# Two-layer transformer with gated FFNs and mixed dilated, differential and latent attention

A Trainium2 kernel in Tile, and a series of changes to it. Each change is traced through the code, then its result is given.

Each layer runs a gated FFN, a `mix` block with three kinds of attention and a second FFN, with activations held transposed and most matmul operands split into float32r `hi` and `lo` halves; `mm3` multiplies two such pairs in three products. Weights arrive strictly in the order of the `blocks` list: `weight` pops the next block, loaded on the sync queue and split by the scalar and vector engines. In `mix`, 64 units (16 `head_c`, 16 `head_a`, 32 `head_b`) pass through a software pipeline over `i` from -5 to 67, with `front` of unit j at `i` = j - 3 and `turn` at `i` = j. `fill` is advanced a fixed number of times per iteration, and `tick` steps every generator in `running` once at the iteration's end. Tiles come from tagged pools (`slots` 52, `big` 7, `psum` 8), and recorded tile accesses produce the semaphore waits.

## The inputs

The reference program's inputs, by name, type and shape:

~~~text
x: float32 [1, 512, 1024]
positions: int32 [1, 512]
ffn1_norm: float32 [2, 1024]
ffn1_w_gate: float32 [2, 1024, 2816]
ffn1_w_up: float32 [2, 1024, 2816]
ffn1_w_down: float32 [2, 2816, 1024]
mix_norm: float32 [2, 1024]
w_in: float32 [2, 1024, 2208]
mla_q_norm: float32 [2, 384]
mla_w_uq: float32 [2, 384, 768]
mla_kv_norm: float32 [2, 256]
mla_w_ukv: float32 [2, 256, 1024]
diff_lambda_q1: float32 [2, 32]
diff_lambda_k1: float32 [2, 32]
diff_lambda_q2: float32 [2, 32]
diff_lambda_k2: float32 [2, 32]
diff_head_norm: float32 [2, 64]
w_out: float32 [2, 1024, 1024]
ffn2_norm: float32 [2, 1024]
ffn2_w_gate: float32 [2, 1024, 2816]
ffn2_w_up: float32 [2, 1024, 2816]
ffn2_w_down: float32 [2, 2816, 1024]
final_norm: float32 [1024]
~~~

## The kernel

This version passes the check below.

~~~python
import math
from contextlib import ExitStack
from functools import partial
import numpy as np
import concourse.bass as bass
import concourse.tile as tile
from concourse import mybir
F32 = mybir.dt.float32
F32R = mybir.dt.float32r
I32 = mybir.dt.int32
AF = mybir.ActivationFunctionType
ALU = mybir.AluOpType
AX = mybir.AxisListType
P = 128
D = 1024
S = 512
DEPTH = 2
DFF = 2816
KD = D // P
QC = S // P
NJ = DFF // P
HJ = NJ // 2
EPS = 1e-6
A_SLOPE = [2.0 ** -(2 * i + 1) for i in range(4)]
C_SLOPE = [2.0 ** -(2 * i + 2) for i in range(4)]
BIG = 3.0e38
G_F1, G_MIX, G_F2, G_FIN, G_Q, G_KV, G_DH = 0, 16, 32, 48, 56, 62, 66
NG = 68
C_ID, C_BONES, C_ONES, C_INV, C_SGN, C_CSC, C_ASC = 0, 128, 256, 384, 385, 386, 388
NCONST = 390
def slowly(steps, n):
    for _ in steps:
        for _ in range(n):
            yield
def finish(steps):
    while True:
        try:
            next(steps)
        except StopIteration as e:
            return e.value
class Kern:
    def __init__(self, ctx, tc, io, out):
        self.tc = tc
        self.nc = tc.nc
        self.io = io
        self.out = out
        pool = lambda name, bufs, **kw: ctx.enter_context(tc.tile_pool(name=name, bufs=bufs, **kw))
        self.keep = pool("keep", 1)
        self.slots = pool("slots", 52)
        self.big = pool("big", 7)
        self.wraw = pool("wraw", 3)
        self.whi = pool("whi", 3)
        self.wlo = pool("wlo", 3)
        self.small = pool("small", 12)
        self.dram = pool("dram", 1, space=bass.MemoryType.DRAM)
        self.psum = pool("psum", 8, space=bass.MemoryType.PSUM)
        self.n = 0
        self.nd, self.ba = [], [[] for _ in range(4)]
        self.running = []
    def name(self, s):
        self.n += 1
        return f"{s}_{self.n}"
    def slot(self, s, dt=F32, parts=P):
        return self.slots.tile([parts, S], dt, tag="s", name=self.name(s))
    def pair(self, s):
        return self.slot(s + "h", F32R), self.slot(s + "l", F32R)
    def bigt(self, s, shape, dt=F32):
        return self.big.tile(shape, dt, tag="b", name=self.name(s))
    def ps(self, s):
        return self.psum.tile([P, S], F32, tag="ps", name=self.name(s))
    def col(self, s, n=1):
        return self.small.tile([P, n], F32, tag=f"c{n}", name=self.name(s))
    def start(self, steps):
        self.running.append(steps)
    def tick(self):
        for g in list(self.running):
            if next(g, 1):
                self.running.remove(g)
    def ticking(self, steps):
        for _ in steps:
            self.tick()
    def settle(self):
        while self.running:
            self.tick()
    def stream(self, blocks):
        self.blocks = blocks
        self.loaded = {}
        self.halves = {}
        self.nload = self.nsplit = self.nget = 0
        self.advance()
    def advance(self, ahead=1):
        nc = self.nc
        while self.nload < len(self.blocks) and self.nload < self.nget + 3:
            src = self.blocks[self.nload]
            t = self.wraw.tile(list(src.shape), F32, tag="w", name=self.name("wr"))
            nc.sync.dma_start(t, src)
            self.loaded[self.nload] = t
            self.nload += 1
        while self.nsplit < self.nload and self.nsplit < self.nget + 1 + ahead:
            t = self.loaded.pop(self.nsplit)
            hi = self.whi.tile(list(t.shape), F32R, tag="w", name=self.name("wh"))
            lo = self.wlo.tile(list(t.shape), F32R, tag="w", name=self.name("wl"))
            nc.scalar.copy(hi, t)
            nc.vector.tensor_tensor(lo, t, hi.bitcast(F32), ALU.subtract)
            self.halves[self.nsplit] = (hi, lo)
            self.nsplit += 1
    def weight(self, ahead=1):
        self.advance(ahead)
        w = self.halves.pop(self.nget)
        self.nget += 1
        return w
    def mm3(self, ps, a, b, first, last):
        mm = self.nc.tensor.matmul
        mm(ps, a[0], b[0], start=first, stop=False)
        mm(ps, a[0], b[1], start=False, stop=False)
        mm(ps, a[1], b[0], start=False, stop=last)
    class Norm:
        pass
    def norm_chunk(self, nm, src, gain, last):
        nc = self.nc
        if gain is not None:
            hi, lo = self.pair("xg")
            nc.scalar.activation(hi, src, AF.Copy, scale=gain)
        sq = self.slot("sq")
        nc.scalar.activation(sq, src, AF.Square)
        yield
        if gain is not None:
            nc.vector.scalar_tensor_tensor(lo, src, gain, hi.bitcast(F32), ALU.mult, ALU.subtract)
            nm.xg.append((hi, lo))
        if nm.acc is None:
            nm.acc = sq
        else:
            nc.gpsimd.tensor_tensor(nm.acc, nm.acc, sq, ALU.add)
        if last:
            yield
            if gain is None or nm.scale:
                nc.scalar.preload_act_table_set("natural_log_exp_and_others")
            r = yield from self.rstd_steps(nm.acc, self.ones, nm.dim)
            if nm.scale:
                nm.rs = self.slot("rs")
                nc.vector.tensor_scalar(nm.rs, r, nm.scale, None, ALU.mult)
            nm.r = r
    def new_norm(self, dim=D, scale=None):
        nm = Kern.Norm()
        nm.xg, nm.acc, nm.r, nm.rc, nm.dim, nm.scale = [], None, None, None, dim, scale
        return nm
    def rstd_steps(self, acc, ones, dim):
        nc = self.nc
        hi, lo = self.pair("ss")
        nc.scalar.copy(hi, acc)
        yield
        nc.vector.tensor_tensor(lo, acc, hi.bitcast(F32), ALU.subtract)
        yield
        ps = self.ps("ssq")
        nc.tensor.matmul(ps, ones, hi, start=True, stop=False)
        nc.tensor.matmul(ps, ones, lo, start=False, stop=True)
        yield
        v = self.slot("var")
        nc.vector.tensor_scalar(v, ps, 1.0 / dim, EPS, ALU.mult, ALU.add)
        yield
        y = self.slot("y")
        nc.scalar.activation(y, v, AF.Ln)
        nc.scalar.activation(y, y, AF.Exp, scale=-0.5)
        yield
        t = self.slot("nt")
        nc.vector.tensor_tensor(t, y, y, ALU.mult)
        nc.vector.tensor_tensor(t, t, v, ALU.mult)
        nc.vector.tensor_scalar(t, t, -0.5, 1.5, ALU.mult, ALU.add)
        r = self.slot("r")
        nc.vector.tensor_tensor(r, t, y, ALU.mult)
        return r
    def rstd(self, acc, ones, dim):
        return finish(self.rstd_steps(acc, ones, dim))
    def split_steps(self, src, s, scale=None, eng=None):
        hi, lo = self.pair(s)
        nc = self.nc
        if scale is None:
            nc.scalar.copy(hi, src)
            yield
            (eng or nc.vector).tensor_tensor(lo, src, hi.bitcast(F32), ALU.subtract)
        else:
            nc.scalar.activation(hi, src, AF.Copy, scale=scale)
            yield
            nc.vector.scalar_tensor_tensor(lo, src, scale, hi.bitcast(F32), ALU.mult, ALU.subtract)
        return hi, lo
    def rcol_steps(self, nm):
        nc = self.nc
        while nm.r is None:
            yield
        ps = self.ps("rc")
        for t in range(QC):
            nc.tensor.transpose(ps[:, t * P:(t + 1) * P], nm.r[:, t * P:(t + 1) * P], self.ident)
        yield
        c = self.col("rcol", 4)
        nc.vector.tensor_copy(c, ps.rearrange("p (t c) -> p t c", t=QC)[:, :, 0])
        nm.rc = c
    def setup(self):
        nc, io, keep = self.nc, self.io, self.keep
        self.x = []
        self.gains = keep.tile([P, NG], F32, name="gains")
        nc.scalar.dma_start(self.gains, io["gains"])
        for k in range(KD):
            t = self.slot("x")
            nc.scalar.dma_start(t, io["xT"][:, k, :])
            self.x.append(t)
        cst = keep.tile([P, NCONST], F32, name="cst")
        nc.scalar.dma_start(cst, io["consts"])
        self.ident = cst[:, C_ID:C_ID + P]
        self.cst = cst
        rep = keep.tile([P, 256], F32R, name="rep")
        nc.vector.tensor_copy(rep, cst[:, C_BONES:C_BONES + 256])
        self.bones = rep[:, 0:P]
        self.ones = rep[:, P:2 * P]
    def setup_angles(self):
        nc, io, keep = self.nc, self.io, self.keep
        cst = self.cst
        self.posr = keep.tile([P, S], I32, name="posr")
        nc.sync.dma_start(self.posr, io["pos"].partition_broadcast(P))
        self.posc = keep.tile([P, QC], I32, name="posc")
        nc.sync.dma_start(self.posc, io["posc"])
        ang = self.slot("ang")
        nc.vector.tensor_copy(ang, self.posr)
        nc.vector.tensor_scalar(ang, ang, cst[:, C_INV:C_INV + 1], None, ALU.mult)
        kk = self.slot("kk")
        magic = 1.5 * 2.0 ** 23
        nc.vector.tensor_scalar(kk, ang, 1.0 / (2 * math.pi), magic, ALU.mult, ALU.add)
        nc.vector.tensor_scalar(kk, kk, magic, None, ALU.subtract)
        c1 = 6.28125
        c2 = float(np.float32(np.floor((2 * math.pi - c1) * 2.0 ** 21) / 2.0 ** 21))
        c3 = 2 * math.pi - c1 - c2
        for c in (c1, c2, c3):
            nc.vector.scalar_tensor_tensor(ang, kk, -c, ang, ALU.mult, ALU.add)
        lim = 3.1415925
        nc.vector.tensor_scalar(ang, ang, lim, -lim, ALU.min, ALU.max)
        self.sinT = keep.tile([P, S], F32, name="sinT")
        self.cosT = keep.tile([P, S], F32, name="cosT")
        nc.scalar.activation(self.sinT, ang, AF.Sin)
        nc.vector.tensor_scalar(self.sinT, self.sinT, cst[:, C_SGN:C_SGN + 1], None, ALU.mult)
        nc.scalar.activation(kk, ang, AF.Sin, scale=0.5)
        nc.vector.tensor_tensor(kk, kk, kk, ALU.mult)
        nc.vector.tensor_scalar(self.cosT, kk, -2.0, 1.0, ALU.mult, ALU.add)
    def setup_bias(self, q):
        nc = self.nc
        d, f, nd = self.slot("di", I32), self.slot("df"), self.slot("nd")
        nc.gpsimd.tensor_tensor(d, self.posr, self.posc[:, q:q + 1].broadcast_to([P, S]), ALU.subtract)
        yield
        nc.vector.tensor_copy(f, d)
        nc.vector.scalar_tensor_tensor(nd, f, -1.0, f, ALU.mult, ALU.min)
        yield
        t = self.dram.tile([P, S], F32, name=f"nd{q}")
        nc.gpsimd.dma_start(t, nd)
        self.nd.append(t)
        for h in range(4):
            b = self.slot("bi")
            nc.gpsimd.dma_start(b, self.io["lncm"][h, :, q, :])
            yield
            nc.gpsimd.tensor_tensor(b, b, nd, ALU.add)
            t = self.dram.tile([P, S], F32, name=f"ba{h}_{q}")
            nc.gpsimd.dma_start(t, b)
            self.ba[h].append(t)
    def setup_all(self):
        self.setup_angles()
        for q in range(QC):
            yield
            yield from self.setup_bias(q)
    def ffn_blocks(self, l, f):
        out = []
        for h in range(2):
            for j in range(HJ):
                for g in range(2):
                    out.append(self.io["wgu"][l, f, h * HJ + j, :, g])
            for m in range(KD):
                out.append(self.io["wdn"][l, f, h, m, :, 0:6])
                out.append(self.io["wdn"][l, f, h, m, :, 6:11])
        return out
    def product(self, ps, w, rhs, ks, first, last, i0=0):
        for k in ks:
            self.mm3(ps, (w[0][:, k - i0, :], w[1][:, k - i0, :]), rhs[k], k == first, k == last)
            if k % 2:
                self.tick()
    def gate_steps(self, nm, pss, hi, lo):
        nc = self.nc
        while nm.r is None:
            yield
        t = self.slot("t1")
        nc.vector.tensor_tensor(t, pss[0], nm.r, ALU.mult)
        yield
        nc.scalar.activation(t, t, AF.Silu)
        yield
        nc.vector.tensor_tensor(t, pss[1], t, ALU.mult)
        yield
        nc.scalar.copy(hi, t)
        yield
        nc.vector.tensor_tensor(lo, t, hi.bitcast(F32), ALU.subtract)
    def down_steps(self, nm, m, ps, after):
        nc = self.nc
        t = self.slot("dt")
        nc.vector.tensor_tensor(t, ps, nm.rs, ALU.mult)
        nc.vector.tensor_tensor(self.x[m], self.x[m], t, ALU.add)
        yield
        if after:
            yield from after(m)
    def ffn(self, nm, after, task=None):
        for half in range(2):
            hh = [self.bigt("hh", [P, 4, S], F32R) for _ in range(3)]
            hl = [self.bigt("hl", [P, 4, S], F32R) for _ in range(3)]
            h = [(hh[k // 4][:, k % 4, :], hl[k // 4][:, k % 4, :]) for k in range(HJ)]
            for j in range(HJ):
                if j == 1 and task and half == 0:
                    self.start(slowly(task, 6))
                w = [self.weight()]
                pss = [self.ps("gu"), self.ps("gu")]
                self.product(pss[0], w[0], nm.xg, range(KD - 1), 0, KD - 1)
                w.append(self.weight())
                self.product(pss[1], w[1], nm.xg, range(KD - 1), 0, KD - 1)
                for g in range(2):
                    self.product(pss[g], w[g], nm.xg, [KD - 1], 0, KD - 1)
                self.start(self.gate_steps(nm, pss, *h[j]))
            if half == 1:
                nm.xg = None
            for m in range(KD):
                ps = self.ps("dn")
                for c in range(2):
                    w = self.weight()
                    self.product(ps, w, h, range(6 * c, 6 + 5 * c), 0, HJ - 1, 6 * c)
                self.start(self.down_steps(nm, m, ps, after if half == 1 else None))
    def scores(self, q, k, rows, qc):
        ps = self.ps("sc")
        c = slice(qc * P, (qc + 1) * P)
        self.mm3(ps, (q[0][rows, c], q[1][rows, c]), (k[0][rows, :], k[1][rows, :]), True, True)
        return ps
    def biased_max(self, ps, bias, scale):
        p, nm = self.slot("p"), self.col("nm")
        self.nc.vector.tensor_tensor_reduce(p, ps, bias, -scale, BIG, ALU.add, ALU.min, accum_out=nm)
        return p, p, nm, -1.0
    def plain_max(self, ps):
        nm = self.col("nm")
        self.nc.vector.tensor_reduce(nm, ps, AX.X, ALU.max, negate=True)
        return None, ps, nm, 1.0
    def exp(self, e):
        p, src, nm, scale = e
        if p is None:
            p = self.slot("p")
        s = self.col("s")
        self.nc.scalar.activation(p, src, AF.Exp, bias=nm, scale=scale, accum_out=s)
        return p, s
    def new_pt(self):
        return (self.bigt("pth", [P, QC, S], F32R), self.bigt("ptl", [P, QC, S], F32R))
    def turn(self, u, pt):
        nc = self.nc
        ps = self.ps("tr")
        for k in range(QC):
            c = slice(k * P, (k + 1) * P)
            nc.tensor.transpose(ps[:, c], u["p"][:, c], self.ident)
        c = slice(u["qc"] * P, (u["qc"] + 1) * P)
        u["t"] = (pt[0][:, :, c], pt[1][:, :, c], ps.rearrange("p (k c) -> p k c", k=QC))
    def turned_hi(self, u):
        hi, lo, src = u["t"]
        self.nc.scalar.copy(hi, src)
    def turned_lo(self, u):
        hi, lo, src = u["t"]
        self.nc.vector.tensor_tensor(lo, src, hi.bitcast(F32), ALU.subtract)
    def weigh(self, v, par, pt, o, odd, light):
        nc = self.nc
        ps = self.ps("av")
        c = slice(odd * P, (odd + 1) * P)
        for k in range(QC):
            nc.tensor.matmul(ps, v[:, par, k, c], pt[0][:, k, :], start=(k == 0), stop=False)
            nc.tensor.matmul(ps, v[:, par, k, c], pt[1][:, k, :], start=False, stop=(k == QC - 1))
        yield
        mine, other = (slice(64, 128), slice(0, 64)) if odd else (slice(0, 64), slice(64, 128))
        if light:
            t = self.slot("ot")
            nc.scalar.copy(t[mine, :], ps[other, :])
            nc.scalar.copy(o[mine, :], ps[mine, :])
            yield
            nc.gpsimd.tensor_tensor(o[mine, :], t[mine, :], o[mine, :], ALU.add)
        else:
            nc.scalar.copy(o[mine, :], ps[other, :])
            yield
            nc.vector.tensor_tensor(o[mine, :], ps[mine, :], o[mine, :], ALU.add)
        yield
    def put_v(self, v, kc, ps, rc):
        nc = self.nc
        src = ps.rearrange("p (a e c) -> p a e c", e=2, c=64)
        dst = v[:, :, kc, :].rearrange("p a (f c) -> p a f c", f=4)
        hi = dst[:, :, 0:4:3, :]
        lo = dst[:, :, 1:3, :]
        nc.scalar.activation(hi, src, AF.Copy, scale=rc)
        yield
        for e in range(2):
            nc.vector.scalar_tensor_tensor(lo[:, :, e, :], src[:, :, e, :], rc, hi[:, :, e, :].bitcast(F32),
                                           ALU.mult, ALU.subtract)
    def mix_blocks(self, l):
        io = self.io
        out = [io["wf"][l, t] for t in range(9, 13)]
        out += [io["wv"][l, :, 2 * i:2 * i + 2] for i in range(4)]
        out += [io["wf"][l, t] for t in range(4, 9)]
        out += [io["wkpe"][l]]
        out += [io["wf"][l, 0], io["wf"][l, 2], io["wuq"][l, :, 4:6], io["wf"][l, 1], io["wf"][l, 3]]
        out += [io["wkvn"][l], io["wuq"][l, :, 0:2], io["wkvv"][l], io["wuq"][l, :, 2:4]]
        out += [io["wo"][l, m] for m in range(KD)]
        return out
    def project(self, nm, act, cols=P):
        w = self.weight()
        ps = self.ps("pj")
        for k in range(KD):
            self.mm3(ps[0:cols], (w[0][:, k, :], w[1][:, k, :]), nm.xg[k], k == 0, k == KD - 1)
            if k % 2:
                yield
        self.start(self.projected(nm, ps, act, cols))
    def projected(self, nm, ps, act, n):
        while nm.r is None:
            yield
        t = self.slot("pt")
        self.nc.vector.tensor_tensor(t[0:n], ps[0:n], nm.r[0:n], ALU.mult)
        yield
        yield from act(t)
    def rope_steps(self, t, n, s):
        nc = self.nc
        sh = self.slot("rsh")
        nc.vector.stream_shuffle(sh[0:n], t[0:n], list(range(16, 32)) + list(range(16)))
        yield
        nc.gpsimd.tensor_tensor(sh[0:n], sh[0:n], self.sinT[0:n], ALU.mult)
        nc.gpsimd.tensor_tensor(t[0:n], t[0:n], self.cosT[0:n], ALU.mult)
        nc.gpsimd.tensor_tensor(t[0:n], t[0:n], sh[0:n], ALU.add)
        yield
        hi, lo = self.pair(s)
        nc.scalar.copy(hi[0:n], t[0:n])
        yield
        nc.vector.tensor_tensor(lo[0:n], t[0:n], hi[0:n].bitcast(F32), ALU.subtract)
        return hi, lo
    def lam_steps(self, l, res):
        nc = self.nc
        lam_init = 0.8 - 0.6 * math.exp(-0.3 * l)
        lv = self.slot("lv")
        nc.sync.dma_start(lv[:, 0:128], self.io["lams"][l:l + 1, :].partition_broadcast(P))
        yield
        yield
        e = self.col("le", 2)
        lam = self.col("lam", 2)
        junk = self.slot("junk")
        for i in range(2):
            nc.vector.tensor_tensor_reduce(junk[:, 0:32], lv[:, 64 * i:64 * i + 32], lv[:, 64 * i + 32:64 * i + 64],
                                           1.0, 0.0, ALU.mult, ALU.add, accum_out=e[:, i:i + 1])
        yield
        nc.scalar.activation(e, e, AF.Exp)
        yield
        nc.vector.tensor_tensor(lam[:, 0:1], e[:, 1:2], e[:, 0:1], ALU.subtract)
        nc.vector.tensor_scalar(lam[:, 0:1], lam[:, 0:1], lam_init, None, ALU.subtract)
        nc.vector.tensor_scalar(lam[:, 1:2], self.gains[:, G_DH + l:G_DH + l + 1], 1.0 - lam_init, None, ALU.mult)
        res["nlam"], res["gdh"] = lam[:, 0:1], lam[:, 1:2]
    def mix(self, l, nm, after):
        nc, io = self.nc, self.io
        g = self.gains
        bt = {}
        ab, cb = {}, {}
        def keep_split(d, key, scale=None):
            def act(t):
                d[key] = yield from self.split_steps(t, key[0], scale)
            return act
        nq, nkv = self.new_norm(384, 96 ** -0.5), self.new_norm(256)
        def keep_norm(n, base, t, last):
            return lambda x: self.norm_chunk(n, x, g[:, base + t:base + t + 1], last)
        def keep_rope(t):
            bt["krot"] = yield from self.rope_steps(t, 32, "krot")
        self.start(self.rcol_steps(nm))
        for t in range(2):
            self.ticking(self.project(nm, keep_split(cb, ("q", t), self.cst[:, C_CSC + t:C_CSC + t + 1])))
        self.start(self.lam_steps(l, bt))
        for t in range(2):
            self.ticking(self.project(nm, keep_split(cb, ("k", t))))
        va = self.bigt("va", [P, 2, QC, 256], F32R)
        vc = self.bigt("vc", [P, 2, QC, 256], F32R)
        pv = [self.ps("pv") for _ in range(QC)]
        for i in range(4):
            w = self.weight()
            for t in range(QC):
                c = slice(t * P, (t + 1) * P)
                for kk in range(2):
                    k = 2 * i + kk
                    self.mm3(pv[t], (nm.xg[k][0][:, c], nm.xg[k][1][:, c]), (w[0][:, kk, :], w[1][:, kk, :]),
                             k == 0, k == KD - 1)
                if i == 3:
                    self.start(self.put_v(va, t, pv[t][:, 0:256], nm.rc[:, t:t + 1]))
                    self.start(self.put_v(vc, t, pv[t][:, 256:512], nm.rc[:, t:t + 1]))
                self.tick()
        def fill():
            for t in range(3):
                yield from self.project(nm, keep_norm(nq, G_Q + 3 * l, t, t == 2))
            for t in range(2):
                yield from self.project(nm, keep_norm(nkv, G_KV + 2 * l, t, t == 1))
            self.start(self.rcol_steps(nkv))
            yield from self.project(nm, keep_rope, 32)
            for t in range(2):
                yield from self.project(nm, keep_split(ab, ("q", t), self.cst[:, C_ASC + t:C_ASC + t + 1]))
                yield from self.project(nm, keep_split(ab, ("k", t)))
                if t == 0:
                    bt["wr"] = self.weight()
                    for i in range(2):
                        self.start(prep_rope(i))
                        yield
                        yield
            nm.xg = nm.acc = None
            bt["wk"] = self.weight()
            bt["wq", 0] = self.weight(0)
            yield
            self.start(prep_pair(0))
            while bt["i"] < 18:
                yield
            bt["wv"] = self.weight(0)
            yield
            yield
            for t in range(QC):
                self.start(prep_v(t))
                yield
        filler = [fill()]
        mixed = {}
        outs = {}
        def middle(u):
            rs = []
            for p, s in u["e"]:
                ri = self.col("ri")
                nc.vector.reciprocal(ri, s)
                rs.append(ri)
            p = u["p"] = u["e"][0][0]
            if len(rs) == 2:
                nc.vector.tensor_tensor(rs[1], rs[1], bt["nlam"], ALU.mult)
            for (q, s), ri in zip(u["e"], rs):
                nc.gpsimd.tensor_scalar(q, q, ri, 1.0, ALU.mult, ALU.mult)
            if len(rs) == 2:
                nc.gpsimd.tensor_tensor(p, p, u["e"][1][0], ALU.add)
        def head_a(h):
            pr, odd = divmod(h, 2)
            rows = slice(64 * odd, 64 * odd + 64)
            st = {}
            def load(u):
                u["b"] = self.slot("bias")
                nc.sync.dma_start(u["b"], self.ba[h][u["qc"]])
            def front(u):
                u["e"] = [self.biased_max(self.scores(ab["q", pr], ab["k", pr], rows, u["qc"]), u["b"], A_SLOPE[h])]
            def post():
                if not odd:
                    outs["a", pr] = self.slot("oa")
                o = outs["a", pr]
                yield from self.weigh(va, pr, st["pt"], o, odd, True)
                if odd:
                    mixed[pr] = yield from self.split_steps(o, "ma", eng=nc.gpsimd)
            return st, load, front, post
        def head_c(h):
            pr, odd = divmod(h, 2)
            st = {}
            def load(u):
                u["b"] = self.slot("bias")
                nc.sync.dma_start(u["b"], self.nd[u["qc"]])
            def front(u):
                u["e"] = []
                for c in range(2):
                    rows = slice(64 * odd + 32 * c, 64 * odd + 32 * c + 32)
                    u["e"].append(self.biased_max(self.scores(cb["q", pr], cb["k", pr], rows, u["qc"]), u["b"], C_SLOPE[h]))
            def post():
                if not odd:
                    outs["c", pr] = self.slot("oc")
                o = outs["c", pr]
                yield from self.weigh(vc, pr, st["pt"], o, odd, False)
                if odd:
                    sq = self.slot("sq")
                    nc.scalar.activation(sq, o, AF.Square)
                    r = yield from self.rstd_steps(sq, self.bones, 64)
                    nc.vector.scalar_tensor_tensor(o, o, bt["gdh"], r, ALU.mult, ALU.mult)
                    yield
                    mixed[6 + pr] = yield from self.split_steps(o, "mc")
            return st, load, front, post
        def prep_v(t):
            if t == 0:
                bt["vb"] = [self.bigt("vb", [P, 2, QC, 256], F32R) for _ in range(2)]
            w = bt["wv"]
            c = slice(t * P, (t + 1) * P)
            ps = self.ps("pv")
            for k in range(2):
                self.mm3(ps, (nkv.xg[k][0][:, c], nkv.xg[k][1][:, c]), (w[0][:, k, :], w[1][:, k, :]), k == 0, k == 1)
            yield
            for i in range(2):
                yield from self.put_v(bt["vb"][i], t, ps[:, 256 * i:256 * i + 256], nkv.rc[:, t:t + 1])
        def prep_rope(t):
            if t == 0:
                bt["qrot"] = []
            w = bt["wr"]
            ps = self.ps("qr")
            for k in range(3):
                self.mm3(ps, (w[0][:, t, k, :], w[1][:, t, k, :]), nq.xg[k], k == 0, k == 2)
            yield
            qt = self.slot("qt")
            nc.vector.tensor_tensor(qt, ps, nq.rs, ALU.mult)
            bt["qrot"].append((yield from self.rope_steps(qt, P, "qrot")))
        def prep_pair(pr):
            wk, wq, qrot, krot = bt["wk"], bt["wq", pr // 2], bt["qrot"], bt["krot"]
            ps = self.ps("qn")
            for k in range(3):
                self.mm3(ps, (wq[0][:, pr % 2, k, :], wq[1][:, pr % 2, k, :]), nq.xg[k], k == 0, k == 2)
            yield
            qe = self.slot("qe")
            nc.vector.tensor_tensor(qe, ps, nq.rs, ALU.mult)
            ps = self.ps("kn")
            for k in range(2):
                self.mm3(ps, (wk[0][:, pr, k, :], wk[1][:, pr, k, :]), nkv.xg[k], k == 0, k == 1)
            yield
            ke = self.slot("ke")
            nc.vector.tensor_tensor(ke, ps, nkv.r, ALU.mult)
            sq, sk = self.split_steps(qe, "qe", eng=nc.gpsimd), self.split_steps(ke, "ke", eng=nc.gpsimd)
            next(sq)
            next(sk)
            yield
            qe, ke = finish(sq), finish(sk)
            yield
            qo, ko = self.pair("qo"), self.pair("ko")
            for i in range(2):
                b = 64 * (pr % 2)
                for dst, src in ((qo[i][0:64], qe[i][64:128]), (ko[i][0:64], ke[i][64:128]),
                                 (qe[i][64:96], qrot[pr // 2][i][b:b + 32]),
                                 (qo[i][64:96], qrot[pr // 2][i][b + 32:b + 64]),
                                 (ke[i][64:96], krot[i][0:32]), (ko[i][64:96], krot[i][0:32])):
                    nc.sync.dma_start(dst.bitcast(F32), src.bitcast(F32))
            bt["qk", 2 * pr], bt["qk", 2 * pr + 1] = (qe, ke), (qo, ko)
        def head_b(h):
            pr, odd = divmod(h, 2)
            st = {}
            def front(u):
                q, k = bt["qk", h]
                u["e"] = [self.plain_max(self.scores(q, k, slice(0, 96), u["qc"]))]
            def post():
                if not odd:
                    outs["b", pr] = self.slot("ob")
                o = outs["b", pr]
                yield from self.weigh(bt["vb"][pr // 2], pr % 2, st["pt"], o, odd, True)
                if odd:
                    mixed[2 + pr] = yield from self.split_steps(o, "mb", eng=nc.gpsimd)
            return st, None, front, post
        units = []
        for hd in [head_c(h) for h in range(4)] + [head_a(h) for h in range(4)] + [head_b(h) for h in range(8)]:
            for qc in range(QC):
                units.append({"qc": qc, "head": hd})
        n = len(units)
        FILL = lambda i: 3 if i < 0 else 2
        at = lambda j: units[j] if 0 <= j < n else None
        for i in range(-5, n + 4):
            bt["i"] = i
            u = at(i + 5)
            if u and u["head"][1]:
                u["head"][1](u)
            u = at(i + 1)
            if u:
                middle(u)
            u = at(i + 2)
            if u:
                u["e"] = [self.exp(e) for e in u["e"]]
            u = at(i - 1)
            if u:
                self.turned_lo(u)
            u = at(i + 3)
            if u:
                u["head"][2](u)
            u = at(i)
            if u:
                st = u["head"][0]
                if u["qc"] == 0:
                    st["pt"] = self.new_pt()
                self.turn(u, st["pt"])
                self.turned_hi(u)
            u = at(i - 2)
            if u and u["qc"] == QC - 1:
                self.start(u["head"][3]())
            if i >= 25 and i % 8 == 1 and i < 48:
                pr = i // 8 - 2
                if pr == 2:
                    bt["wq", 1] = self.weight(0)
                self.start(prep_pair(pr))
            for _ in range(FILL(i)):
                if filler and next(filler[0], 1):
                    filler.clear()
            self.tick()
        order = [0, 1, 6, 7, 2, 3, 4, 5]
        xs = {}
        def load_x(m):
            if m < KD:
                xs[m] = self.slot("x")
                nc.sync.dma_start(xs[m], self.xd[m])
        def add_steps(m, ps):
            nc.vector.tensor_tensor(xs[m], xs[m], ps, ALU.add)
            self.x[m] = xs[m]
            yield
            yield from after(m)
        for m in range(3):
            load_x(m)
        for m in range(KD):
            load_x(m + 3)
            w = self.weight()
            ps = self.ps("po")
            for i, k in enumerate(order):
                while k not in mixed:
                    self.tick()
                self.mm3(ps, (w[0][:, k, :], w[1][:, k, :]), mixed[k], i == 0, i == KD - 1)
                if i % 2:
                    self.tick()
            self.start(add_steps(m, ps))
    def run(self):
        nc, g = self.nc, self.gains_cols
        blocks = []
        for l in range(DEPTH):
            blocks += self.ffn_blocks(l, 0) + self.mix_blocks(l) + self.ffn_blocks(l, 1)
        self.setup()
        self.stream(blocks)
        self.xd = [self.dram.tile([P, S], F32, name=f"xd{k}") for k in range(KD)]
        nm = self.new_norm(scale=0.5)
        for k in range(KD):
            self.start(self.norm_chunk(nm, self.x[k], g(G_F1, k), k == KD - 1))
            self.tick()
        self.tick()
        def follow(base, scale=None, store=False):
            nxt = self.new_norm(scale=scale)
            def after(m):
                if store:
                    nc.sync.dma_start(self.xd[m], self.x[m])
                yield from self.norm_chunk(nxt, self.x[m], None if base is None else g(base, m), m == KD - 1)
                if store:
                    self.x[m] = None
            return nxt, after
        for l in range(DEPTH):
            nxt, after = follow(G_MIX + 8 * l, None, True)
            self.ffn(nm, after, self.setup_all() if l == 0 else None)
            nm = nxt
            nxt, after = follow(G_F2 + 8 * l, 0.5)
            self.mix(l, nm, after)
            nm = nxt
            nxt, after = follow(G_F1 + 8 * (l + 1), 0.5) if l + 1 < DEPTH else follow(None)
            self.ffn(nm, after)
            nm = nxt
        self.settle()
        for k in range(KD):
            o = self.slot("out")
            nc.vector.scalar_tensor_tensor(o, self.x[k], g(G_FIN, k), nm.r, ALU.mult, ALU.mult)
            nc.sync.dma_start(self.out[:, k, :], o)
    def gains_cols(self, base, k):
        return self.gains[:, base + k:base + k + 1]
def emit(tc, io, out):
    with ExitStack() as ctx, tc.manual_schedule():
        Kern(ctx, tc, io, out).run()
def host_layout(inp):
    f = {k: np.asarray(v) for k, v in inp.items()}
    ca = np.ascontiguousarray
    a = {}
    a["xT"] = ca(f["x"][0].T.reshape(KD, P, S).transpose(1, 0, 2))
    pos = f["positions"].astype(np.int32, copy=False)
    a["pos"] = ca(pos.reshape(1, S))
    a["posc"] = ca(pos.reshape(QC, P).T)
    def gu(w):
        return w.reshape(DEPTH, KD, P, NJ, P).transpose(0, 3, 2, 1, 4)
    a["wgu"] = ca(np.stack([np.stack([gu(f[n + "_w_gate"]), gu(f[n + "_w_up"])], axis=3)
                            for n in ("ffn1", "ffn2")], axis=1))
    a["wdn"] = ca(np.stack([f[n + "_w_down"].reshape(DEPTH, 2, HJ, P, KD, P).transpose(0, 1, 4, 3, 2, 5)
                            for n in ("ffn1", "ffn2")], axis=1))
    w = f["w_in"].reshape(DEPTH, KD, P, -1).transpose(0, 2, 1, 3)
    feats = [0, 128, 256, 384] + [768 + P * i for i in range(5)] + [1440 + P * i for i in range(4)]
    a["wf"] = ca(np.stack([w[..., c:c + P] for c in feats], axis=1))
    a["wkpe"] = ca(w[..., 1408:1440])
    a["wv"] = ca(np.concatenate([w[..., 512:768], w[..., 1952:2208]], axis=-1))
    uq = f["mla_w_uq"].reshape(DEPTH, 3, P, 8, 96)
    nope = uq[..., :64].reshape(DEPTH, 3, P, 4, P)
    rope = uq[..., 64:].reshape(DEPTH, 3, P, 2, P)
    a["wuq"] = ca(np.concatenate([nope, rope], axis=3).transpose(0, 2, 3, 1, 4))
    ukv = f["mla_w_ukv"].reshape(DEPTH, 2, P, 8, 128)
    a["wkvn"] = ca(ukv[..., :64].reshape(DEPTH, 2, P, 4, P).transpose(0, 2, 3, 1, 4))
    a["wkvv"] = ca(ukv[..., 64:].reshape(DEPTH, 2, P, 512).transpose(0, 2, 1, 3))
    a["wo"] = ca(f["w_out"].reshape(DEPTH, KD, P, KD, P).transpose(0, 3, 2, 1, 4))
    def cols(v):
        return v.reshape(-1, P).T
    dh = f["diff_head_norm"]
    a["gains"] = ca(np.concatenate([
        cols(f["ffn1_norm"]), cols(f["mix_norm"]), cols(f["ffn2_norm"]), cols(f["final_norm"]),
        cols(f["mla_q_norm"]), cols(f["mla_kv_norm"]), np.concatenate([dh, dh], axis=1).T], axis=1))
    a["lams"] = ca(np.concatenate([f["diff_lambda_q1"], f["diff_lambda_k1"],
                                   f["diff_lambda_q2"], f["diff_lambda_k2"]], axis=1))
    c = np.zeros((P, NCONST), np.float32)
    p = np.arange(P)
    c[:, C_ID:C_ID + P] = np.eye(P)
    c[:, C_BONES:C_BONES + P] = (p[:, None] // 64) == (p[None, :] // 64)
    c[:, C_ONES:C_ONES + P] = 1.0
    inv = np.float32(10000.0) ** (-np.arange(16, dtype=np.float32) / np.float32(16))
    c[:, C_INV] = inv[p % 16]
    c[:, C_SGN] = np.where(p % 32 < 16, -1.0, 1.0)
    for t in range(2):
        c[:, C_CSC + t] = [32 ** -0.5 / C_SLOPE[2 * t + i // 64] for i in range(P)]
        c[:, C_ASC + t] = [0.125 / A_SLOPE[2 * t + i // 64] for i in range(P)]
    a["consts"] = c
    d = np.abs(np.arange(S)[:, None] - np.arange(S)[None, :])
    n = (d <= 64) * 1 + ((d % 4 == 0) & (d <= 256)) * 1 + (d % 16 == 0) * 1
    ln = np.where(n > 0, np.log(np.maximum(n, 1)), -1e30).astype(np.float32)
    ln = ln.reshape(QC, P, S).transpose(1, 0, 2)
    a["lncm"] = np.stack([ln * np.float32(1.0 / s) for s in A_SLOPE])
    return a
def kernel(**inputs):
    import concourse.bacc as _bacc
    from concourse.bass_utils import run_bass_kernel_spmd as _run
    nc = _bacc.Bacc("TRN2", target_bir_lowering=False, num_devices=1)
    arrays, io = {}, {}
    for name, a in host_layout(inputs).items():
        arrays[f"in_{name}_dram"] = a
        io[name] = nc.dram_tensor(f"in_{name}_dram", a.shape, mybir.dt.from_np(a.dtype), kind="ExternalInput").ap()
    out = nc.dram_tensor("out_0_dram", (P, KD, S), F32, kind="ExternalOutput").ap()
    with tile.TileContext(nc) as tc:
        emit(tc, io, out)
    r = _run(nc, [arrays], core_ids=[0])
    y = r.results[0]["out_0_dram"]
    return np.ascontiguousarray(y.transpose(1, 0, 2).reshape(1, D, S).transpose(0, 2, 1))
~~~

## The check

Each version is built for the chip and then run in the instruction-level simulator with its race detector on. The run must end, and the outputs must be finite and agree with the reference within bounds. A version can fail by a data race (a PSUM bank conflict among them), a semaphore race, a deadlock, NaN or inf, wrong values, a read of memory that it has not written, or a refusal by the build. The simulator fills memory that was never written with NaN and refuses most reads of bytes that still belong to an earlier tile. Tile gives a tile its slot at its first write; tiles of one tag take their slots in the order in which the code first writes them, while other ready work may be reordered; a deadlock over slots is found when the kernel is built.

## Change 1, to the kernel above

~~~diff
--- before.py
+++ after.py
@@ -397,8 +397,8 @@
         out += [io["wv"][l, :, 2 * i:2 * i + 2] for i in range(4)]
         out += [io["wf"][l, t] for t in range(4, 9)]
         out += [io["wkpe"][l]]
-        out += [io["wf"][l, 0], io["wf"][l, 2], io["wuq"][l, :, 4:6], io["wf"][l, 1], io["wf"][l, 3]]
-        out += [io["wkvn"][l], io["wuq"][l, :, 0:2], io["wkvv"][l], io["wuq"][l, :, 2:4]]
+        out += [io["wf"][l, t] for t in range(4)]
+        out += [io["wuq"][l, :, 4:6], io["wkvv"][l], io["wkvn"][l], io["wuq"][l, :, 0:2], io["wuq"][l, :, 2:4]]
         out += [io["wo"][l, m] for m in range(KD)]
         return out
     def project(self, nm, act, cols=P):
@@ -494,26 +494,9 @@
             yield from self.project(nm, keep_rope, 32)
             for t in range(2):
                 yield from self.project(nm, keep_split(ab, ("q", t), self.cst[:, C_ASC + t:C_ASC + t + 1]))
+            for t in range(2):
                 yield from self.project(nm, keep_split(ab, ("k", t)))
-                if t == 0:
-                    bt["wr"] = self.weight()
-                    for i in range(2):
-                        self.start(prep_rope(i))
-                        yield
-                        yield
             nm.xg = nm.acc = None
-            bt["wk"] = self.weight()
-            bt["wq", 0] = self.weight(0)
-            yield
-            self.start(prep_pair(0))
-            while bt["i"] < 18:
-                yield
-            bt["wv"] = self.weight(0)
-            yield
-            yield
-            for t in range(QC):
-                self.start(prep_v(t))
-                yield
         filler = [fill()]
         mixed = {}
         outs = {}
@@ -572,8 +555,6 @@
                     mixed[6 + pr] = yield from self.split_steps(o, "mc")
             return st, load, front, post
         def prep_v(t):
-            if t == 0:
-                bt["vb"] = [self.bigt("vb", [P, 2, QC, 256], F32R) for _ in range(2)]
             w = bt["wv"]
             c = slice(t * P, (t + 1) * P)
             ps = self.ps("pv")
@@ -583,8 +564,6 @@
             for i in range(2):
                 yield from self.put_v(bt["vb"][i], t, ps[:, 256 * i:256 * i + 256], nkv.rc[:, t:t + 1])
         def prep_rope(t):
-            if t == 0:
-                bt["qrot"] = []
             w = bt["wr"]
             ps = self.ps("qr")
             for k in range(3):
@@ -607,12 +586,8 @@
             yield
             ke = self.slot("ke")
             nc.vector.tensor_tensor(ke, ps, nkv.r, ALU.mult)
-            sq, sk = self.split_steps(qe, "qe", eng=nc.gpsimd), self.split_steps(ke, "ke", eng=nc.gpsimd)
-            next(sq)
-            next(sk)
-            yield
-            qe, ke = finish(sq), finish(sk)
-            yield
+            qe = yield from self.split_steps(qe, "qe", eng=nc.gpsimd)
+            ke = yield from self.split_steps(ke, "ke", eng=nc.gpsimd)
             qo, ko = self.pair("qo"), self.pair("ko")
             for i in range(2):
                 b = 64 * (pr % 2)
@@ -640,6 +615,32 @@
         for hd in [head_c(h) for h in range(4)] + [head_a(h) for h in range(4)] + [head_b(h) for h in range(8)]:
             for qc in range(QC):
                 units.append({"qc": qc, "head": hd})
+        def prep_chain():
+            while filler:
+                yield
+            bt["wr"] = self.weight(0)
+            yield
+            yield
+            bt["wv"] = self.weight(0)
+            bt["qrot"] = []
+            for t in range(2):
+                self.start(prep_rope(t))
+                yield
+            bt["vb"] = [self.bigt("vb", [P, 2, QC, 256], F32R) for _ in range(2)]
+            for t in range(QC):
+                self.start(prep_v(t))
+                yield
+            bt["wk"] = self.weight(0)
+            yield
+            for pr in range(4):
+                if pr % 2 == 0:
+                    bt["wq", pr // 2] = self.weight(0)
+                    yield
+                    yield
+                while bt["i"] < 23 + 8 * pr or len(bt["qrot"]) < 2:
+                    yield
+                self.start(prep_pair(pr))
+        self.start(prep_chain())
         n = len(units)
         FILL = lambda i: 3 if i < 0 else 2
         at = lambda j: units[j] if 0 <= j < n else None
@@ -670,11 +671,6 @@
             u = at(i - 2)
             if u and u["qc"] == QC - 1:
                 self.start(u["head"][3]())
-            if i >= 25 and i % 8 == 1 and i < 48:
-                pr = i // 8 - 2
-                if pr == 2:
-                    bt["wq", 1] = self.weight(0)
-                self.start(prep_pair(pr))
             for _ in range(FILL(i)):
                 if filler and next(filler[0], 1):
                     filler.clear()
~~~

The change reorders the blocks in `mix_blocks` and moves the latent-attention preparation out of `fill` and the unit loop into a new generator, `prep_chain`, started before that loop. Two things are to be checked: whether each `bt["qk", h]` is set before `head_b`'s `front` reads it, and whether `big`'s seven buffers cover `vb`, `va`, `vc` and the live `pth`/`ptl` tiles when `vb` is first written.

`fill` gets 15 calls for `i` below 0 and two per iteration after that; ten projections of four yields end it in call 41, at `i` = 12. In the ticks that follow, `prep_chain` takes `wr` at 12, `wv` at 14, `wk` at 20 and `bt["wq", 0]` at 21, which is the order of the new list. It starts `prep_pair(pr)` in tick 23 + 8·pr. `tick` walks a copy of `running`, so the five steps fall in ticks 24 to 28 + 8·pr, and the fifth sets `bt["qk", 2 * pr]`. `front` reads it at 29 + 8·pr.

`put_v` first writes `vb[0]` in tick 18 and `vb[1]` in tick 19. The last `weigh` on `vc` is in tick 17. `va` and the first `head_a` pair are live, so `vb` makes five. The next pair, written at 20 and 21, makes seven; `weigh` in tick 21 ends the older pair before the one due at 24.

With q, q, k, k projected in turn, `ab["k", 0]` is set in tick 12, and `head_a` first reads it at `i` = 13.

Verdict: it passes the check.

Result: the version passed the check.

## Change 2, to the kernel above

~~~diff
--- before.py
+++ after.py
@@ -502,15 +502,7 @@
                         yield
                         yield
             nm.xg = nm.acc = None
-            bt["wk"] = self.weight()
-            bt["wq", 0] = self.weight(0)
-            yield
-            self.start(prep_pair(0))
-            while bt["i"] < 18:
-                yield
-            bt["wv"] = self.weight(0)
-            yield
-            yield
+            bt["wv"] = self.weight()
             for t in range(QC):
                 self.start(prep_v(t))
                 yield
~~~

The change removes from `fill` the fetches of `bt["wk"]` and `bt["wq", 0]`, the start of `prep_pair(0)` and the wait on `bt["i"]`, and fetches `bt["wv"]` at once. Two things are to be checked: whether the block `self.weight()` returns for `bt["wv"]` is `io["wkvv"]` in the order of `mix_blocks`, and whether every `bt` entry read by `prep_pair` and `head_b` is set beforehand.

`fill` yields 40 times in its ten projections and four times around `prep_rope`. It has 15 calls before `i` = 0 and two per iteration from there, so call 45, at `i` = 14, passes `nm.xg = nm.acc = None` and takes `bt["wv"]`. The blocks up to `io["wf"][l, 3]` have gone to their projections and to `wr`. The next entry of `mix_blocks` is `io["wkvn"][l]`, and `weight` pops by position alone. `host_layout` lays that block out as 128 × 4 × 2 × 128, whereas `wkvv` is 128 × 2 × 512.

In the tick at `i` = 14, `prep_v(0)` forms `w[0][:, 0, :]`, which is 2 × 128 = 256 columns. Its output `ps` is a `[P, S]` tile with 512 columns. The first matmul of `mm3`, at k = 0, cannot be built.

A second fault stands at the other place. Nothing now sets `bt["wk"]` or `bt["wq", 0]`, and `prep_pair(1)` reads them at `i` = 25; `front` reads `bt["qk", 0]` at 29. Both lie after `i` = 14, so the column mismatch is met first.

Verdict: the build refuses it.

Result: the version was refused by the build.

~~~text
AssertionError: matmul output free dimension mismatch: expected 256 (rhs free dimension), but got 512
  line 673, in mix: self.tick()
  line 77, in tick: if next(g, 1):
  line 573, in prep_v: self.mm3(ps, (nkv.xg[k][0][:, c], nkv.xg[k][1][:, c]), (w[0][:, k, :], w[1][:, k, :]), k == 0, k == 1)
  line 114, in mm3: mm(ps, a[0], b[0], start=first, stop=False)
~~~

## Change 3, to the kernel above

~~~diff
--- before.py
+++ after.py
@@ -607,12 +607,8 @@
             yield
             ke = self.slot("ke")
             nc.vector.tensor_tensor(ke, ps, nkv.r, ALU.mult)
-            sq, sk = self.split_steps(qe, "qe", eng=nc.gpsimd), self.split_steps(ke, "ke", eng=nc.gpsimd)
-            next(sq)
-            next(sk)
-            yield
-            qe, ke = finish(sq), finish(sk)
-            yield
+            qe = yield from self.split_steps(qe, "qe", eng=nc.gpsimd)
+            ke = yield from self.split_steps(ke, "ke", eng=nc.gpsimd)
             qo, ko = self.pair("qo"), self.pair("ko")
             for i in range(2):
                 b = 64 * (pr % 2)
~~~

In `prep_pair`, the change replaces the paired stepping of the `qe` and `ke` splits by two `yield from` calls, one after the other. Two things are to be checked: whether `bt["qk", 2 * pr]` and `bt["qk", 2 * pr + 1]` are still set before `head_b`'s `front` reads them, and whether both halves of `qe` and `ke` are written before the `nc.sync.dma_start` copies are issued.

`prep_pair` now runs as: `qn` matmuls; `qe` product and `kn` matmuls; `ke` product and `hi` of `qe`; `lo` of `qe` and `hi` of `ke`; `lo` of `ke`, the copies and the two `bt["qk", ...]` entries. That is four yields and five steps. `fill` starts `prep_pair(0)` in its call 46, at `i` = 15, and the loop starts the others at 25, 33 and 41, each ahead of that iteration's `self.tick()`. The fifth steps fall in ticks 19, 29, 37 and 45. `front` reads `bt["qk", 2 * pr]` at 29, 37, 45 and 53, and the odd heads four iterations later, so every entry exists.

`split_steps` returns its pair only after it has emitted both writes, and `yield from` binds `qe` and `ke` to that result. All four writes therefore stand in the code before the twelve `nc.sync.dma_start` calls, and each copy out of `qe` or `ke` is recorded as a reader of them. The Trainium skill, "DMA: Bandwidth & Descriptors", says one queue does not order two DMAs; the recorded overlap makes the copy into `qe[i][64:96]` wait for the one reading `qe[i][64:128]`.

Verdict: it passes the check.

Result: the version passed the check.

## Change 4, on top of change 1

~~~diff
--- before.py
+++ after.py
@@ -586,8 +586,12 @@
             yield
             ke = self.slot("ke")
             nc.vector.tensor_tensor(ke, ps, nkv.r, ALU.mult)
-            qe = yield from self.split_steps(qe, "qe", eng=nc.gpsimd)
-            ke = yield from self.split_steps(ke, "ke", eng=nc.gpsimd)
+            sq, sk = self.split_steps(qe, "qe", eng=nc.gpsimd), self.split_steps(ke, "ke", eng=nc.gpsimd)
+            next(sq)
+            next(sk)
+            yield
+            qe, ke = finish(sq), finish(sk)
+            yield
             qo, ko = self.pair("qo"), self.pair("ko")
             for i in range(2):
                 b = 64 * (pr % 2)
~~~

In `prep_pair`, the change replaces two successive `yield from` splits by stepping the `qe` and `ke` splits together, with a yield after the `hi` halves and another after the `lo` halves. Two things are to be checked: whether `bt["qk", h]` is set before `head_b`'s `front` reads it, and whether the new first-write order of the four `slots` tiles leaves each a slot that can be freed.

`prep_pair` steps through: `qn` matmuls; `qe` and `kn`; `ke` with both `hi` halves; both `lo` halves; the copies and `bt["qk", ...]`. `prep_chain` starts it in tick 23 + 8·pr, by when `qrot` has its two entries (tick 20). `tick` walks a copy of `running`, so the five steps take ticks 24 to 28 + 8·pr. `front` of unit 32 + 8·pr runs at `i` = 29 + 8·pr, after the entries are set.

The first-write order is now `hi` of `qe`, `hi` of `ke`, `lo` of `qe`, `lo` of `ke`. In tick 26, for pr = 0, these `slots` tiles have accesses still ahead: 18 in `nq`, `nkv`, `qrot` and `krot`; 4 in `ab`; 3 `p` and 2 `bias`; 6 in the `head_c` and `head_a` outputs; 4 here, raw and `hi`. That is 37 of 52. In tick 27 the two `lo` tiles arrive as the raw ones end. Later pairs have finished with `ab` and stay under 40. Every other slot belongs to a tile whose accesses all stand earlier in the code, so none waits on a later instruction.

Verdict: it passes the check.

Result: the version passed the check.
